# A change to a kernel

A Trainium2 kernel in raw Bass. Each change is traced through the code before it is run; then its result is given, and at the end why.

## The inputs

From the reference program:

~~~python
D_MODEL = 1024
BATCH = 1
SEQ = 256
DEPTH = 2
GRID_W = 64
CTX_LEN = 256
D_MIX = D_MODEL
HEAD_DIM = 64
CONV_CH = D_MIX // 4
CONV_K = 3
ATT_HEADS = D_MIX // 2 // HEAD_DIM
ATT_KV_HEADS = 2
ATT_GROUP = ATT_HEADS // ATT_KV_HEADS
WINDOW = 128
BLOCK = 128
GLA_HEADS = D_MIX // 4 // HEAD_DIM
GLA_DK = HEAD_DIM
GLA_DV = HEAD_DIM
GLA_RANK = 16
GLA_NORMALIZER = 16.0
GLA_CHUNK = 32
D_FF = ((8 * D_MODEL + 3 * 256 - 1) // (3 * 256)) * 256
N_MOD = 6
ROPE_BASE = 10000.0
EPS = 1e-6
COL_SIZES = (CONV_CH, CONV_CH, CONV_CH,
             ATT_HEADS * HEAD_DIM, ATT_KV_HEADS * HEAD_DIM, ATT_KV_HEADS * HEAD_DIM,
             GLA_HEADS * GLA_DK, GLA_HEADS * GLA_DK, GLA_HEADS * GLA_DV, GLA_HEADS * GLA_DV,
             2 * GLA_RANK)
N_IN = sum(COL_SIZES)
COL_SPLITS = tuple(int(v) for v in np.cumsum(COL_SIZES)[:-1])
N_MEM = 256
MLSTM_HEADS = 4
MLSTM_HEAD_DIM = D_MODEL // 16
MLSTM_WIDTH = MLSTM_HEADS * MLSTM_HEAD_DIM
MLSTM_CHUNK = 64
MLSTM_CONV = 4
def setup_inputs(seed=0):
    out = dict(first_inputs(seed))
    for name, value in second_inputs(seed + 1).items():
        if name != "x":
            out[name + "_2"] = value
    return out
def setup_inputs(seed=0):
    import zlib
    import numpy as np
    out = dict(_drawn_inputs(seed))
    spreads = {}
    factors = {'attn_sink': 3.886,
     'gla_norm_g': 3.989,
     'mlstm_b_i_2': 51.435,
     'conf_ln_b_2': 3.094,
     'norm_xattn_w_2': 3.54,
     'norm_final_w_2': 8.481,
     'mlstm_norm_w_2': 3.621}
    for name, (base, spread) in spreads.items():
        noise = np.random.default_rng([zlib.crc32(name.encode()), seed]).standard_normal(out[name].shape)
        drawn = base * np.exp(spread * noise) if base else spread * noise
        out[name] = __import__('jax').numpy.asarray(drawn.astype(out[name].dtype))
    for name, factor in factors.items():
        out[name] = (out[name] * factor).astype(out[name].dtype)
    return out
~~~

## The kernel

This version passes the check below. Parts that the changes do not touch are left out, as marked.

~~~python
from contextlib import ExitStack
import numpy as np
import concourse.bass as bass
from concourse import mybir
F32 = mybir.dt.float32
F32R = mybir.dt.float32r
U8 = mybir.dt.uint8
ALU = mybir.AluOpType
ACT = mybir.ActivationFunctionType
AX = mybir.AxisListType
P = 128
D = 1024
KT = D // P
T = 256
TT = T // P
EPS = 1e-6
DEPTH = 2
FF = 2816
FT = FF // P
HD = 64
N_EXP = 8
# ... lines 22 to 33 left out
def vector_columns():
    at, n = {}, 0
    for layer in range(DEPTH):
# ... lines 37 to 39 left out
    for layer in range(DEPTH):
# ... lines 41 to 44 left out
        at[name, 0] = (n, n + width)
# ... lines 46 to 48 left out
CONST = {}
N_CONST = 0
for _name, _w in (("mean", P), ("pair", 32), ("ident", P), ("head_mean", P), ("tri", P), ("tri_r", P), ("ones", P),
                  ("strict", P), ("rot", P), ("iota", P), ("masks", 7 * P), ("cos", T), ("sin", T)):
# ... lines 53 to 58 stand in the diff
CONV_AT = 7
TAPS = 31
FIRST_SPLITS = (IN_SPLITS, 2 * IN_SPLITS + 4 + 2 * FFN_PIECES)
def stream_kinds():
# ... lines 63 to 66 left out
def split_place(s):
    kinds = stream_kinds()
    at = [n for n, kind in enumerate(kinds) if kind == "split"]
    return at[s] if s < len(at) else s - len(at) + len(kinds)
def build(nc, A, y_out):
    with ExitStack() as ctx:
        place = {"at": -(-nc.sbuf_base // 32) * 32}
        def sb(name, shape, dt=F32, over=None):
            n = int(np.prod(shape[1:])) * (1 if dt == U8 else 4)
            at = place[over] if over else place["at"]
            if not over:
                place[name] = at
                place["at"] += -(-n // 32) * 32
            return nc.alloc_sbuf_tensor_at(name, shape, dt, offset=at)
        xT = sb("xT", [P, KT, 2 * T])
        h_parts = sb("h_parts", [P, 2, KT, 2 * T], F32R)
        a_hi, h_lo = h_parts[:, 0], h_parts[:, 1]
        place["a_hi"], place["h_lo"] = place["h_parts"], place["h_parts"] + KT * 2 * T * 4
        hT = sb("hT", [P, KT, 2 * T], over="h_lo")
        place["a_rest"] = place["a_hi"] + 4 * 2 * T * 4
        turned_probs = sb("turned_probs", [P, 4, 2 * T], over="a_hi")
        gates_now = sb("gates_now", [P, 4, 2 * T], over="a_rest")
        mixT = sb("mixT", [P, KT, 2 * T])
        mix_lo = sb("mix_lo", [P, KT, 2 * T], F32R, over="mixT")
        Z = sb("Z", [P, FT * 2 * T])
        Zr = sb("Zr", [P, FT * 2 * T], F32R, over="Z")
        tok = sb("tok", [P, 4 * 384])
        ring = sb("ring", [P, SLOTS, PIECE])
        ring_lo = sb("ring_lo", [P, SLOTS, PIECE], F32R, over="ring")
# ... lines 96 to 103 stand in the diff
        c_in = sb("c_in", [P, KT * 2])
        c_mat = sb("c_mat", [P, KT, 62])
        sc = sb("sc", [P, 96])
        keys = sb("keys", [P, 4, T])
        overflow = sb("overflow", [P, 1], mybir.dt.int32)
        assert place["at"] <= nc.sbuf_usable_end
        psum = ctx.enter_context(nc.psum_tensor("psum", [P, 8, 512], F32))
        bank = [psum[:, i, :] for i in range(8)]
        Zt = Z[:, :].rearrange("p (f n) -> p f n", n=2 * T)
        hflat = hT[:, :, :].rearrange("p a b -> p (a b)")
# ... lines 114 to 117 left out
        def v(name, layer=0, lo=0, hi=None):
# ... lines 119 to 121 left out
        def sem(name):
            if name not in sems:
                sems[name] = ctx.enter_context(nc.semaphore(name))
            return sems[name]
        def await_next(e, name, n=1):
            k = seen[e.engine, name] = seen.get((e.engine, name), 0) + n
            e.wait_ge(sem(name), k)
        def base(e, name):
            return seen.get((e.engine, name), 0)
        def advance(e, name, n):
            seen[e.engine, name] = base(e, name) + n
# ... lines 133 to 139 left out
        def phase_others(e):
            me = {nc.tensor.engine: "pe", nc.scalar.engine: "act", nc.vector.engine: "dve"}[e.engine]
            for other in ("pe", "act", "dve"):
                if other != me:
                    await_next(e, f"phase_{other}")
# ... lines 145 to 162 left out
        def split_ahead(e, who, more=1, it=0, upto=None):
            wanted[who] = wanted.get(who, AHEAD) + more
            end = wanted[who] if upto is None else min(wanted[who], upto)
            for s in range(splits.get(who, 0), end):
                n = split_place(s)
                raw, hi, lo = ring[:, n % SLOTS, :], ring_hi[:, s % SPLITS, :], ring_lo[:, n % SLOTS, :]
                if who == "act":
# ... lines 170 to 172 left out
                    e.activation(hi, raw, ACT.Copy).then_inc(sem("piece_rounded"), 1)
# ... lines 174 to 177 left out
        def mm(pe, *args, last_of=None, **kw):
            ins = pe.matmul(*args, **kw)
            if last_of:
                ins.then_inc(sem(last_of), 1)
            elif stream["release"]:
                ins.then_inc(sem("piece_used"), 1)
                stream["release"] = False
            return ins
# ... lines 186 to 189 left out
        def pe_products(pe, groups, ready, who=None, late=None, at=range(4), inside=lambda k: None, before=lambda g: None,
# ... lines 191 to 194 left out
            def term(g, k):
# ... lines 196 to 200 left out
                for i, (w, a) in enumerate(((hi, 0), (hi, 1), (lo, 0))):
                    last = k == len(terms) - 1 and i == 2
# ... lines 203 to 228 left out
        def take_products(e, me, groups, who=None, between=lambda g: None, upto=None, at=range(4), held_back=()):
            for g, (_, rows_, n, evs, held) in enumerate(groups):
# ... lines 231 to 237 left out
                for ev in evs:
                    if ev[0] == "copy":
                        _, out, scale, a, b = ev
# ... lines 241 to 265 left out
        def copy(out, n, scale=1.0):
            return [("copy", out, scale, 0, n)]
        def feature_major(outs, a, b, scale=1.0, rows_=P):
# ... lines 269 to 274 left out
        def token_major(outs, first=0, lo=0, n=256, held="new", of=None):
# ... lines 276 to 283 left out
        def pe_mean(pe, b, tiles, n0, n1, last_of="mean_square"):
# ... lines 285 to 301 left out
        def dve_sum_squares(dve, k, n0, n1, last, gained=False):
            dve.wait_ge(sem("squared"), base(dve, "squared") + k + 1)
# ... lines 304 to 310 left out
        def act_square_residual(n):
            def step(act, g):
                if g == 0:
                    act.preload_act_table_set("natural_log_exp_and_others")
                for k in {3: (0, 1), 5: (2, 3), 7: (4, 5, 6, 7)}.get(g, ()):
                    act.wait_ge(sem("product_out_dve"), base(act, "product_out_dve") - g + k)
# ... lines 317 to 325 left out
        def act_rms(act, b, n0, n1, tile=0):
# ... lines 327 to 329 left out
            act.activation(rs, rs, ACT.Exp, scale=-0.5).then_inc(sem("inverse_rms"), 1)
# ... lines 331 to 366 left out
        def dve_later_half(dve, segment, first, ready="late_split"):
# ... lines 368 to 385 left out
        def act_last_norm(act):
            await_next(act, "mean_square")
            link(act, act.activation(rs_last, bank[2][:, 0:T], ACT.Ln, bias=EPS))
            act.activation(rs_last, rs_last, ACT.Exp, scale=-0.5).then_inc(sem("inverse_rms"), 1)
        gained = Z[:, 0:KT * T].rearrange("p (k n) -> p k n", k=KT)
        def dve_last_norm(dve, pre):
# ... lines 392 to 396 left out
            for b in range(4):
                tiles = slice(2 * b, 2 * b + 2)
                dve.tensor_tensor(hT[:, tiles, 0:T], gained[:, tiles, :], rs_last.unsqueeze(1).to_broadcast([P, 2, T]),
                                  ALU.mult).then_inc(sem("y_ready"), 1)
        def act_split_mix(act, tiles, n):
            for k in tiles:
                act.activation(a_hi[:, k, 0:n], mixT[:, k, 0:n], ACT.Copy).then_inc(sem("mix_rounded"), 1)
# ... lines 404 to 411 left out
        def hid(f, part, of=None):
# ... lines 413 to 427 left out
        def pe_ffn(pe, run, off=0, ready="h_split", between=lambda f: None):
            def up(w, f, k):
                last = k == KT - 1
# ... lines 431 to 477 left out
        def act_ffn(act, run, off, gains=None, between=lambda f: None, down_step=lambda j: None):
            act.preload_act_table_set("silu_and_others")
            for f in range(FT + 1):
                if f < FT:
# ... lines 482 to 485 left out
                    act.activation(up_rests(f), up_parts(run, f)[1], ACT.Copy).then_inc(sem("up_rest"), 1)
                if f >= 1:
                    act.wait_ge(sem("hidden_full"), run * FT + f)
                    act.activation(hid(f - 1, 0), hid(f - 1, 1, Z), ACT.Copy).then_inc(sem("hidden_rounded"), 1)
# ... lines 490 to 556 left out
        def pe_attention(pe, pairs, between=lambda i: None, amid=lambda i: None):
# ... lines 558 to 560 left out
            def scores(i):
                if i < n:
# ... lines 563 to 567 left out
                    for j in range(len(p["scores"][0])):
                        for e in range(2):
                            l, r, m = p["scores"][e][j]
                            last = j == len(p["scores"][0]) - 1
# ... lines 572 to 590 left out
            for i in range(n + MIX):
                if i < n and pairs[i].get("late"):
                    turn(i)
                    pe.wait_ge(sem("product_out_act"), base(pe, "product_out_act"))
                    pe.wait_ge(sem("product_out_dve"), base(pe, "product_out_dve"))
# ... lines 596 to 772 left out
        def act_mod_rows(act, m):
            act.wait_ge(sem("mod_sums"), m + 1)
            act.activation(mod_row(m), rows_bank(m), ACT.Copy).then_inc(sem("mod_rows"), 1)
# ... lines 776 to 795 left out
        def act_rows_sum(act, layer, b):
            act.wait_ge(sem("mod_sums"), EARLY + 2 * layer + b + 1)
            act.activation(rows_m[:, b, :], rows_sum(b), ACT.Copy).then_inc(sem("mod_rows"), 1)
# ... lines 799 to 858 left out
        def dve_first_take(dve, k):
# ... lines 860 to 863 left out
            link(dve, dve.scalar_tensor_tensor(a1[:, 0, 0, k, :], modT[:, 0, 8 + k, :], 1.0,
                                               v("norm1", 0, k, k + 1).to_broadcast([P, 2]), ALU.add, ALU.mult))
        def dve_first(dve):
# ... lines 867 to 871 left out
            advance(dve, "squared", KT)
# ... lines 873 to 876 left out
            for k in range(KT):
                await_next(dve, "mod_columns")
                dve_first_take(dve, k)
                for s in range(2):
                    dve_norm_tile(dve, [b1_segment(0, 0, s)], k)
                await_next(dve, "h_rounded")
# ... lines 883 to 889 stand in the diff
                if i == 0:
                    phase_done(pe)
                    phase_others(pe)
# ... lines 893 to 897 left out
        def act_mod_heads(act, layer):
            def step(i):
                if i == 3:
                    act_first_keys(act, layer, gK[0])
                if i == 5:
                    act_first_keys(act, layer, gK[1]).then_inc(sem("level_exp"), 1)
# ... lines 904 to 906 left out
        def b1_segment(layer, which, s, tile=0):
# ... lines 908 to 913 left out
        def pe_context_mean(pe):
            pe.wait_ge(sem("squared"), base(pe, "squared") + 5)
# ... lines 916 to 946 left out
        def act_in_steps(act, layer):
            def step(g):
                if g in (GATES_IN + 1, GATES_IN + 2):
                    act_log_sigmoid(act, Z[:, 1024 * (g - GATES_IN - 1):1024 * (g - GATES_IN)])
                if g == TURNS + 1:
                    await_next(act, "values_turned")
                    act.activation(tok[:, :].rearrange("p (t n) -> p t n", t=4)[:, :, 0:P],
                                   bank[7].rearrange("p (t n) -> p t n", t=4), ACT.Copy).then_inc(sem("values_taken"), 1)
# ... lines 955 to 997 left out
        def b1_pairs(layer):
            pairs = []
            for s in range(2 if layer == 0 else 1):
                for t in range(4):
                    for q in range(TT):
# ... lines 1003 to 1005 left out
                        if s == 0:
                            mask = const("masks", 0, 512) if q == 1 else const("masks", 384, 896)
                        else:
                            mask = const("masks", 128, 384)
                        sinks = [v("sink", layer, h, h + 1) for h in (t, t + 4)]
                        pairs.append(dict(apart=None, turns=None, alone=False, nk=nk, mask=mask, init=sinks, sinks=sinks,
                            scores=[[(Zt[r, 6 + t, at], Zt[r, 10, keys[0]:keys[1]], nk)] for r in HALVES],
                            v=[[tok[:, b * 384 + g * HD:b * 384 + (g + 1) * HD] for b in range(keys[0] // P, keys[1] // P)]
                               for g in range(2)],
                            place=[(r, slice(0, P)) for r in HALVES], out=mixT[:, 2 + t, at]))
            return pairs
        gB = [Zt[:, 18 + 2 * d:20 + 2 * d, :] for d in range(2)]
        gG = mixflat[:, 1024:3072].rearrange("p (t c) -> p t c", t=4)
        from_start = Zt[:, 0:4, :]
        from_end = Zt[:, 18:22, :]
        steps_now = mixflat[:, 1024:3072].rearrange("p (i n) -> p i n", i=4)
        decays = [gates_now[:, :, :], keys[:, :, :]]
        for _l in range(2, 7):
# ... lines 1024 to 1029 stand in the diff
        gK = [from_start[:, 2:4, :], from_end[:, 0:2, :]]
        gQ = [from_end[:, 2:4, :], from_start[:, 0:2, :]]
        gO = psum[:, 0:2, :].rearrange("p b (u c n) -> p c (b u) n", u=2, c=2)
        gD = sc[:, 64:80].rearrange("p (d t c) -> p d t c", d=2, t=4)
        GQ, GK = Zt[:, 11:13, :], Zt[:, 13:15, :]
# ... lines 1035 to 1037 left out
        def pe_gla_gates(pe, layer):
            for t in range(4):
                for d in range(2):
                    ps = bank[4 + 2 * d + t // 2][:, (t % 2) * 256:(t % 2 + 1) * 256]
                    at = slice(32 * d, 32 * d + 17)
# ... lines 1043 to 1061 left out
        def act_gla_edges(act):
            for d in range(2):
                for c in range(2):
                    edge = slice(P - 1, 512, P) if d == 0 else slice(0, 512, P)
                    act.activation(gD[:, d, :, c], gB[d][:, c, edge], ACT.Exp)
        gate_halves = [(gG[:, 2 * i:2 * i + 2, :].rearrange("p t c -> p (t c)"), Z[:, 1024 * i:1024 * (i + 1)])
                       for i in range(2)]
        def dve_gla_gates(dve):
            for half, (g, t_abs) in enumerate(gate_halves):
# ... lines 1071 to 1079 left out
            for g, t_abs in gate_halves:
                await_next(dve, "log1p")
                dve.scalar_tensor_tensor(g, t_abs, -1.0 / 16, g, ALU.mult, ALU.add).then_inc(sem("log_gates"), 1)
        def gla_level(l, buf, n):
            h = 1 << l
# ... lines 1085 to 1142 stand in the diff
                for a, b, d in blocks:
                    for u in range(2):
# ... lines 1145 to 1158 stand in the diff
            for u in range(2):
                await_next(act, "level")
                ins = act.activation(by_halves(keys_now[:, :, at], l)[:, :, :, u, :], by_halves(gK[u][:, :, at], l)[:, :, :, u, :],
                                     ACT.Copy)
            ins.then_inc(sem("level_keys"), 1)
        def dve_gate_steps(dve, layer):
# ... lines 1165 to 1167 left out
            for d in range(2):
                b = gB[d][:, :, 0:n].rearrange("p c (t m) -> p c t m", m=P)
                o = out[:, 1 - d]
                here, last, edge = ((slice(1, P), slice(0, P - 1), slice(0, 1)) if d == 0
                                    else (slice(0, P - 1), slice(1, P), slice(P - 1, P)))
                for c in range(2):
                    dve.tensor_tensor(o[:, c, :, here], b[:, c, :, here], b[:, c, :, last], ALU.subtract)
                ins = dve.tensor_copy(o[:, :, :, edge], b[:, :, :, edge])
            ins.then_inc(sem("level_decay"), 1)
        def act_gate_exp(act, layer):
            n = 2 * T if layer == 0 else T
            await_next(act, "level_decay")
            act.wait_ge(sem("product_out_dve"), base(act, "product_out_dve"))
# ... lines 1181 to 1191 left out
        def dve_merge(dve, layer, l, part):
# ... lines 1193 to 1195 left out
            at = slice(part * n, (part + 1) * n)
            d = decays[l][:, :, part * 2 * nb:(part + 1) * 2 * nb].rearrange("p i (b u) -> p i b u", u=2)
# ... lines 1198 to 1200 left out
            ins = dve.tensor_tensor(lower, lower, d[:, :, :, 1].unsqueeze(3).to_broadcast(wide), ALU.mult)
            if l < LEVELS - 1:
                ins.then_inc(sem("level"), 1)
            return dve.tensor_tensor(upper, upper, d[:, :, :, 0].unsqueeze(3).to_broadcast(wide), ALU.mult)
        def act_gla_levels(act, layer):
            n = 2 * T if layer == 0 else T
# ... lines 1207 to 1215 stand in the diff
                for part in range(2):
                    act_split_mix(act, (2 * l - 4 + part,), n)
                    act_level_keys(act, layer, l, part)
            if layer:
                for d in range(2):
                    for t in (2, 3):
                        edge = t * P + (P - 1 if d == 0 else 0)
                        for c in range(2):
                            ins = act.activation(gK[d][:, c, t * P:(t + 1) * P], gB[d][:, c, t * P:(t + 1) * P], ACT.Exp,
                                                 scale=-1.0, bias=gB[d][:, c, edge:edge + 1])
                    link(act, ins)
                    act.nop().then_inc(sem("key_exp"), 1)
            for part in range(2):
# ... lines 1229 to 1236 stand in the diff
                if i == 0:
                    phase_others(dve)
                if i == 3:
                    await_next(dve, "level_exp")
# ... lines 1241 to 1243 left out
                    dve_block_decays(dve, layer, l)
                if i == end:
                    phase_done(dve)
                    await_next(dve, "level_exp")
# ... lines 1248 to 1279 stand in the diff
            if layer == 0:
                dve_mod_take(dve, 1, levels.start, levels.start, MOD_PIECES)
                dve_mod_take(dve, 1, levels.start, MOD_PIECES, levels.stop)
            else:
# ... lines 1284 to 1288 left out
        def pe_gla_out(pe, layer):
            outs = (0, 1, 2, 3) if layer == 0 else (0, 1)
            def turn(b):
                ready = ((2, 0, 0), (1, 0, 2))[layer][b]
                if ready:
                    await_next(pe, "keys_decayed", ready)
                for j in (2 * b, 2 * b + 1):
                    d, t = STEPS[j]
                    for c in range(2):
                        ins = pe.transpose(kv(j)[:, c * P:(c + 1) * P], gK[d][:, c, t * P:(t + 1) * P],
                                           const("ident"))
                ins.then_inc(sem("keys_turned"), 1)
            def within(ts):
                for t in ts:
                    for h in range(4):
                        mm(pe, gO[(h % 2) * HD:(h % 2 + 1) * HD, h // 2, t, :],
                           tok[:, t * 384 + P + h * HD:t * 384 + P + (h + 1) * HD], gA[:, t, h, :],
                           start=t % 2 == 0 and h < 2, stop=False, skip_group_check=True)
            def step(b):
                await_next(pe, "keys_copied")
                for j in (2 * b, 2 * b + 1):
                    t = STEPS[j][1]
                    for c in range(2):
                        mm(pe, kv(j)[:, c * P:(c + 1) * P], gKt[:, j, c * P:(c + 1) * P],
                           tok[:, t * 384 + P + c * P:t * 384 + P + (c + 1) * P], start=True, stop=True,
# ... lines 1314 to 1319 stand in the diff
            step(1)
            within(outs[2:])
            step(2)
            first = base(pe, "state_first")
            own = base(pe, "state")
            uses = [(i, d) for i in range(3) for d in range(2) if ORDER[d][i + 1] in outs]
            for i, d in uses:
# ... lines 1327 to 1329 left out
                else:
                    pe.wait_ge(sem("state"), own + 2 * (i - 1) + d + 1)
                for c in range(2):
                    for r in range(2):
                        rr = slice(r * HD, (r + 1) * HD)
                        last = (i, d) == uses[-1] and c == 1 and r == 1
                        mm(pe, gO[rr, c, t, :], gS[rr, state(d, i), c, rr], gQ[d][rr, c, t * P:(t + 1) * P],
                           start=False, stop=True, skip_group_check=True, last_of="gla_sum" if last else None)
# ... lines 1338 to 1381 left out
        def act_gla_norm(act, layer):
# ... lines 1383 to 1391 left out
            for c in range(2):
                act.activation(gR[:, c, 0:n], gR[:, c, 0:n], ACT.Exp, scale=-0.5).then_inc(sem("head_rms"), 1)
# ... lines 1394 to 1442 left out
        def act_x_first_squares(act, g):
            if g == 0:
                act.preload_act_table_set("natural_log_exp_and_others")
            for k in {3: (0, 1), 5: (2, 3), 7: (4, 5, 6, 7)}.get(g, ()):
                act.wait_ge(sem("product_out_dve"), base(act, "product_out_dve") - g + k)
                act_square(act, k, 0, 2 * T if k < 6 else T)
        def act_x_first_norm(act):
            act_rms(act, 5, 0, T)
            for k in range(KT):
                act_apply_tile(act, [b1_segment(0, 1, 0)], k)
                if k == 4:
                    for tile in (6, 7):
                        act.wait_ge(sem("product_out_dve"), base(act, "product_out_dve") - 7 + tile)
# ... lines 1456 to 1569 left out
        def act_mixer(act, layer):
            def step(g):
# ... lines 1572 to 1583 left out
                if g == VARS:
                    await_next(act, "head_mean_square")
                    link(act, act.activation(rms2(0), bank[7][:, 0:T], ACT.Ln, bias=EPS, scale=4.0))
                    act.activation(rms2(0), rms2(0), ACT.Exp, scale=-0.5).then_inc(sem("head_rms"), 1)
# ... lines 1588 to 1602 left out
        def dve_taps(dve, layer, first, end):
# ... lines 1604 to 1619 left out
            if end == TAPS:
                dve.wait_ge(sem("tap_added"), done + TAPS)
# ... lines 1622 to 1743 left out
        def act_m_norm(act, layer):
# ... lines 1745 to 1749 left out
            act.activation(both, both, ACT.Exp, scale=-0.5).then_inc(sem("head_rms"), 1)
# ... lines 1751 to 1800 left out
        def pe_value_fill(pe, layer):
# ... lines 1802 to 1805 left out
            def fill(n):
                for g, k in [todo.pop(0) for _ in range(n)]:
# ... lines 1808 to 1813 left out
                    for m, (w, part) in enumerate(((weights[0], 0), (weights[0], 1), (weights[1], 0))):
                        last = k == KT - 1 and m == 2
# ... lines 1816 to 1871 left out
        LG = sc[:, 0:16].rearrange("p (t e) -> p t e", t=2)
# ... lines 1873 to 1900 left out
        def pe_turn_tokens(pe, tiles, added=True):
            for k in tiles:
                if added:
                    pe.wait_ge(sem("product_out_dve"), base(pe, "product_out_dve") - (KT - 1 - k))
# ... lines 1905 to 1936 left out
        def act_router_squares(act, g):
            if g == 0:
                act.preload_act_table_set("natural_log_exp_and_others")
            for tiles in {3: ((0, 1),), 5: ((2, 3),), 7: ((4, 5, 6, 7),)}.get(g, ()):
                for k in tiles:
                    act.wait_ge(sem("product_out_dve"), base(act, "product_out_dve") - g + k)
# ... lines 1943 to 1975 left out
        def dve_router(dve):
# ... lines 1977 to 1979 left out
            for t in range(2):
                other = LG[:, t].unsqueeze(1).to_broadcast([P, N_EXP, N_EXP])
                own = LG[:, t].unsqueeze(2).to_broadcast([P, N_EXP, N_EXP])
# ... lines 1983 to 1997 left out
            dve_places(dve, [slice(0, 1), slice(1, 2)]).then_inc(sem("e_selected"), 1)
# ... lines 1999 to 2025 left out
        def pe_scatter(pe, pre, s, i, blocks):
            pe.wait_ge(sem(pre + "_y_split"), s * 2 + (2 if max(blocks) >= 2 else 1))
# ... lines 2028 to 2072 left out
        def act_gather_gates(act, pre, r, i):
            act.wait_ge(sem(pre + "_gates_turned"), r + 1)
            act.activation(place_t[i], bank[3][:, 0:T], ACT.Copy)
            act.activation(gate_slot[i], bank[3][:, T:T + 2], ACT.Copy).then_inc(sem(pre + "_gates_placed"), 1)
# ... lines 2077 to 2093 left out
        def pe_expert(pe, pre, r, i, it, pair, late_gates=False, final=False):
# ... lines 2095 to 2104 left out
            for j in range(PAIRS):
                if j >= 2:
                    pe.wait_ge(sem(pre + "_full"), r * PAIRS + j - 1)
                for k in range(KT):
# ... lines 2109 to 2112 left out
                    for m, (wp, ap) in enumerate(THREE):
                        last = k == KT - 1 and m == 2
# ... lines 2115 to 2126 left out
            for q in range(2 * FT):
# ... lines 2128 to 2134 left out
                for m, (wp, ap) in enumerate(THREE):
                    last = f == FT - 1 and m == 2
# ... lines 2137 to 2293 left out
        def act_two_norms(act):
# ... lines 2295 to 2297 left out
            act.activation(rs_two, rs_two, ACT.Exp, scale=-0.5).then_inc(sem("inverse_rms"), 1)
# ... lines 2299 to 2313 left out
        def act_mem_root(act, f):
# ... lines 2315 to 2319 left out
            if f == MEM_ROOT:
# ... lines 2321 to 2323 left out
                act.activation(rs_mem, rs_mem, ACT.Exp, scale=-0.5).then_inc(sem("inverse_rms"), 1)
# ... lines 2325 to 2365 left out
        def _(sp):
            sp.dma_start(c_in[:, :], A["c"]).then_inc(sem("c_in"), 16)
            sp.dma_start(cst[:, 0:N_FIRST], A["constants"][:, 0:N_FIRST]).then_inc(sem("consts_in"), 16)
            def load(n, s):
                src = A["stream"][n] if isinstance(n, int) else A["stream"][bass.ds(n, 1)].rearrange("o p c -> (o p) c")
                sp.dma_start(ring[:, s, :], src).then_inc(sem(f"piece_in_{s}"), 16)
            sp.dma_start(xT[:, :, 0:T], A["xT"]).then_inc(sem("x_in"), 16)
            sp.dma_start(xT[:, :, T:2 * T], A["ctxT"]).then_inc(sem("context_in"), 16)
            sp.dma_start(vec[:, :], A["vectors"]).then_inc(sem("vectors_in"), 16)
            for n in (3, 4):
                load(n, n)
            for m in range(IN_Z):
                sp.dma_start(z_piece(m), A["first_mods"][m]).then_inc(sem(f"first_mod_{m}"), 16)
            for n in (0, 1, 2, 5):
                load(n, n)
            for n in range(SLOTS, 2 * SLOTS):
                sp.wait_ge(sem("piece_used"), n - SLOTS + 1)
# ... lines 2383 to 2389 stand in the diff
                for s in range(SLOTS):
                    sp.wait_ge(sem("piece_used"), (r - 1) * SLOTS + s + 1)
                    load(r * SLOTS + s, s)
            for s in range(n_pieces % SLOTS):
                sp.wait_ge(sem("piece_used"), (rounds - 1) * SLOTS + s + 1)
                load(rounds * SLOTS + s, s)
            sp.wait_ge(sem("phase_dve"), EXPERT_PHASES)
            with sp.If(sp.value_load(overflow[0:1, 0:1], min_val=0, max_val=1) > 0):
                again = N_EXP * FFN_PIECES
                with sp.Fori(0, again // SLOTS, 1) as r:
                    for s in range(SLOTS):
                        sp.wait_ge(sem("piece_used"), n_pieces + r * SLOTS + s - SLOTS + 1)
                        load(r * SLOTS + (n_pieces + s - again), (n_pieces + s) % SLOTS)
                sp.wait_ge(sem("y_ready"), 8)
            sp.nop()
            for b in range(4):
                sp.wait_ge(sem("y_ready"), b + 1)
                tiles = slice(2 * b, 2 * b + 2)
                sp.dma_start(y_out[:, tiles, :], hT[:, tiles, 0:T]).then_inc(sem("y_stored"), 16)
            sp.wait_ge(sem("y_stored"), 64)
        @block.tensor
        def _(pe):
            for layer in range(DEPTH):
# ... lines 2413 to 2419 left out
                pe.wait_ge(sem("product_out_dve"), base(pe, "product_out_dve") - 1)
# ... lines 2421 to 2436 left out
            for layer in range(DEPTH):
# ... lines 2438 to 2444 left out
                pe.wait_ge(sem("product_out_act"), base(pe, "product_out_act") - 2)
                heads_before[layer] = base(pe, "heads_out")
                pe_attention(pe, fox_pairs() + mlstm_pairs(), **pe_value_fill(pe, layer))
                pe.wait_ge(sem("neg_max"), base(pe, "neg_max"))
                pe.wait_ge(sem("scores_read"), base(pe, "scores_read"))
# ... lines 2450 to 2454 left out
                pe.wait_ge(sem("product_out_act"), base(pe, "product_out_act"))
                pe.wait_ge(sem("product_out_dve"), base(pe, "product_out_dve"))
# ... lines 2457 to 2656 left out
                    dve.nop()
        @block.gpsimd
        def _(pool):
# ... lines 2660 to 2666 stand in the diff
                for shift in range(4):
                    for q in range(4):
                        pool.dma_start(CPS[32 * shift:32 * shift + 32, 0, q, :],
# ... lines 2670 to 2672 left out
def constants():
    r = np.arange(P)
# ... lines 2675 to 2677 left out
    c["head_mean"] = (r[:, None] // HD == r[None, :] // HD) / HD
# ... lines 2679 to 2682 left out
    c["pair"] = r[:, None] % 32 == np.arange(32)[None, :]
    c["iota"] = np.tile(r + 1, (P, 1))
    rot = np.zeros((P, P))
# ... lines 2686 to 2691 left out
    zero = np.zeros((P, P))
    after = np.where(r[None, :] >= r[:, None], 0.0, NEG)
    upto = np.where(r[None, :] <= r[:, None], 0.0, NEG)
    c["masks"] = np.concatenate([after, zero, zero, zero, upto, zero, zero], 1)
    inv = np.float32(10000.0) ** (-np.arange(16, dtype=np.float32) / np.float32(16))
    t = np.arange(T)
    pos = np.stack([t // 64, t % 64]).astype(np.float32)
    ch = r % HD
    ang = pos[ch // 32] * inv[ch % 16][:, None]
    c["cos"], c["sin"] = np.cos(ang), np.sin(ang)
# ... lines 2702 to 2713 stand in the diff
    return w.reshape(k // P, P, n // width, width).transpose(2, 1, 0, 3).reshape(-1, P, PIECE)
def ffn_pieces(gate, up, down):
    g = gate.reshape(KT, P, FT, P).transpose(2, 1, 0, 3)
    u = up.reshape(KT, P, FT, P).transpose(2, 1, 0, 3)
# ... lines 2718 to 2723 left out
def conv_piece(w):
    out = np.zeros((4, 32, 2, 4, 8, 32), np.float32)
    for tap in range(TAPS):
# ... lines 2727 to 2735 left out
def kernel(**inputs):
# ... lines 2737 to 2740 left out
    first = i["w_mod"][0][:, 0:2 * D].reshape(D, 2, KT, P).transpose(0, 2, 1, 3).reshape(D, 2 * D)
# ... lines 2742 to 2801 left out
    consts, level_masks = constants()
# ... lines 2803 to 2810 left out
    A = {}
    for name, a in arrays.items():
        A[name] = nc.dram_tensor(f"in_{name}", a.shape, mybir.dt.from_np(a.dtype), kind="ExternalInput").ap()
# ... lines 2814 to 2818 left out
~~~

## The check

Each version is built for the chip and then run in the instruction-level simulator with its race detector on. The run must end, and the outputs must be finite and agree with the reference within bounds. A version can fail by a data race, a semaphore race, a deadlock, NaN or inf, wrong values, a read of memory that it has not written, or a refusal by the build. The simulator fills memory that was never written with NaN and refuses most reads of bytes that still belong to an earlier tile.

## Change 1, to the kernel above

~~~diff
--- before.py
+++ after.py
@@ -53,6 +53,8 @@
     CONST[_name] = (N_CONST, N_CONST + _w)
     N_CONST += _w
 LEVELS = 7
+BLOCK = 32
+BLOCK_LEVELS = 5
 N_FIRST = CONST["pair"][1]
 WINDOWS = (MOD_PIECES, 2 * MOD_PIECES - EARLY - MOD_PIECES)
 IN_SPLITS = 11
@@ -96,8 +98,8 @@
         ring_hi = sb("ring_hi", [P, SPLITS, PIECE], F32R)
         cst = sb("cst", [P, N_CONST])
         vec = sb("vec", [P, N_VEC])
-        lvl_mask = sb("lvl_mask", [P, LEVELS, P], U8)
-        other_w = sb("other_w", [P, DEPTH, TAPS], over="lvl_mask")
+        lvl_mask = sb("lvl_mask", [P, BLOCK_LEVELS, BLOCK], U8)
+        other_w = sb("other_w", [P, DEPTH, TAPS])
         gate_w = sb("gate_w", [64, DEPTH, 256])
         modT = sb("modT", [P, DEPTH, 48, 2])
         a1 = sb("a1", [P, DEPTH, 2, KT, 2])
@@ -883,7 +885,7 @@
                 dve_rest_tile(dve, [b1_segment(0, 0, 0), b1_segment(0, 0, 1)], k, "h_split")
         def dve_level_masks(dve):
             dve.wait_ge(sem("rest_in"), 48)
-            dve.tensor_copy(lvl_mask[:, :, :].rearrange("p l n -> p (l n)"), Z[:, 20 * 2 * T:20 * 2 * T + LEVELS * P])
+            dve.tensor_copy(lvl_mask[:, :, :].rearrange("p l n -> p (l n)"), Z[:, 20 * 2 * T:20 * 2 * T + BLOCK_LEVELS * BLOCK])
         def pe_mod_heads(pe, layer):
             n = len(IN_HEADS[layer])
             def step(i):
@@ -1024,6 +1026,7 @@
             _at = 3100 + 4 * (T - (2 * T >> (_l - 1)))
             decays.append(hflat[:, _at:_at + 4 * (2 * T >> _l)].rearrange("p (i n) -> p i n", i=4))
         gA = hflat[:, 0:2048].rearrange("p (t h n) -> p t h n", t=4, h=4)
+        gA_blocks = hflat[:, 2048:2560].rearrange("p (u w n) -> p u w n", u=2, n=BLOCK)
         keys_now = Zt[:, 4:6, :]
         gKt = Z[:, 2048:3584].rearrange("p (j n) -> p j n", j=6)
         gS = Z[:, 3584:5120].rearrange("p (i c n) -> p i c n", i=6, c=2)
@@ -1085,58 +1088,57 @@
             x = buf[:, :, 0:n].rearrange("p c (b u h) -> p c b u h", u=2, h=h)
             return x[:, :, :, 0, :], x[:, :, :, 1, :]
         def gram(t, h):
-            return bank[2 * (t % 3) + h % 2][:, (2 * (t // 3) + h // 2) * P:(2 * (t // 3) + h // 2 + 1) * P]
+            return bank[2 * (t % 2) + h % 2][:, (2 * (t // 2) + h // 2) * P:(2 * (t // 2) + h // 2 + 1) * P]
         def grams(t):
-            half = t // 3 * 2 * P
-            return psum[:, 2 * (t % 3):2 * (t % 3) + 2, half:half + 2 * P].rearrange("p u (v n) -> p u v n", v=2)
+            half = t // 2 * 2 * P
+            return psum[:, 2 * (t % 2):2 * (t % 2) + 2, half:half + 2 * P].rearrange("p u (v n) -> p u v n", v=2)
         def by_bank(t):
             return gA[:, t].rearrange("p (v u) n -> p u v n", v=2)
+        def block_banks(i):
+            return 2 + 2 * (i % 2)
+        def block_grams(i, nt):
+            b = block_banks(i)
+            return psum[:, b:b + 2, 256:256 + nt * 2 * BLOCK].rearrange("p u (w n) -> p u w n", n=BLOCK)
+        def blocks_kept(nt):
+            return gA_blocks[:, :, 0:2 * nt, :]
+        def halves_of(nt):
+            return range(0, nt // 2), range(nt // 2, nt)
         def in_level(layer, l):
             n = len(IN_LEVELS[layer])
             return IN_LEVELS[layer][l * n // 4:(l + 1) * n // 4] if l < 4 else ()
+        def pe_blocks(pe, i, tiles, keys_at, queries_at):
+            for t in tiles:
+                for c in range(2):
+                    at = 256 + (2 * t + c) * BLOCK
+                    for a in range(0, P, BLOCK):
+                        for u in range(2):
+                            r = slice(u * HD, (u + 1) * HD)
+                            mm(pe, bank[block_banks(i) + u][a:a + BLOCK, at:at + BLOCK],
+                               keys_at[r, c, t * P + a:t * P + a + BLOCK], queries_at(t, r, c, a), start=True, stop=True,
+                               last_of="grams" if (t, c, a, u) == (tiles[-1], 1, P - BLOCK, 1) else None)
         def pe_gla_levels(pe, layer):
-            tiles = range(4 if layer == 0 else 2)
+            nt = 4 if layer == 0 else 2
             rd = base(pe, "gram_read")
-            for t in tiles:
-                if t == min(2, tiles[-1]):
-                    phase_others(pe)
-                if t == 3:
-                    pe.wait_ge(sem("gram_read"), rd + 1)
-                for h in range(4):
-                    r = slice((h % 2) * HD, (h % 2 + 1) * HD)
-                    mm(pe, gram(t, h), GK[r, h // 2, t * P:(t + 1) * P],
-                       GQ[r, h // 2, t * P:(t + 1) * P], start=True, stop=True,
-                       last_of="grams" if h == 3 else None)
-            nt = len(tiles)
-            for l in range(LEVELS):
-                if l == MASKED:
-                    advance(pe, "level", 4 * (MASKED - 1))
-                for t in tiles:
-                    if t % (nt // 2) == 0:
-                        if 1 <= l < MASKED:
-                            await_next(pe, "level_keys")
-                        else:
-                            await_next(pe, "level", 2 if l else 1)
-                    if t == 3 and l < MASKED - 1:
-                        pe.wait_ge(sem("gram_read"), rd + (l + 1) * nt + 1)
-                    elif t == 0 and l < MASKED:
-                        pe.wait_ge(sem("gram_read"), rd + (l + 1) * nt)
-                    elif l < MASKED - 1:
-                        pe.wait_ge(sem("gram_read"), rd + l * nt + t + 1)
-                    if l >= MASKED:
-                        pe_direct(pe, l, t)
-                        continue
-                    for h in range(4):
-                        r = slice((h % 2) * HD, (h % 2 + 1) * HD)
-                        at = slice(t * P, (t + 1) * P)
-                        mm(pe, gram(t, h), (keys_now if l else GK)[r, h // 2, at], queries_now(l, t, r, h // 2), start=True, stop=True,
-                           last_of="grams" if h == 3 else None)
+            for tiles in halves_of(nt):
+                pe_blocks(pe, 0, tiles, GK, lambda t, r, c, a: GQ[r, c, t * P + a:t * P + a + BLOCK])
+            phase_others(pe)
+            for l in range(BLOCK_LEVELS):
+                if l:
+                    pe.wait_ge(sem("gram_read"), rd + l)
+                for tiles in halves_of(nt):
+                    await_next(pe, "level_keys" if l else "level")
+                    pe_blocks(pe, l + 1, tiles, keys_now if l else GK, lambda t, r, c, a: queries_now(l, t, r, c, a))
                 for m in in_level(layer, l):
                     pe_mod_add(pe, layer, 1, m)
+            advance(pe, "level", 4 * (BLOCK_LEVELS - 1))
+            for l in range(BLOCK_LEVELS, LEVELS):
+                for tiles in halves_of(nt):
+                    await_next(pe, "level", 2)
+                    for t in tiles:
+                        pe_direct(pe, l, t, t == tiles[-1])
             pe_columns_of(pe, layer, 1)
-            await_next(pe, "gram_read", nt * (1 + MASKED))
-        MASKED = 5
-        def pe_direct(pe, l, t):
+            await_next(pe, "gram_read", 1 + BLOCK_LEVELS)
+        def pe_direct(pe, l, t, last):
             w = 1 << l
             blocks = [(lo + d * w, lo + (1 - d) * w, d) for lo in range(0, P, 2 * w) for d in range(2)]
             for c in range(2):
@@ -1145,14 +1147,14 @@
                         r = slice(u * HD, (u + 1) * HD)
                         mm(pe, gram(t, 2 * c + u)[a:a + w, b:b + w], gK[d][r, c, t * P + a:t * P + a + w],
                            gQ[d][r, c, t * P + b:t * P + b + w], start=True, stop=True,
-                           last_of="grams" if (c, a, u) == (1, blocks[-1][0], 1) else None)
+                           last_of="grams" if last and (c, a, u) == (1, blocks[-1][0], 1) else None)
         def by_halves(x, l):
             return x.rearrange("p c (b u h) -> p c b u h", u=2, h=1 << l)
-        def queries_now(l, t, r, c):
+        def queries_now(l, t, r, c, a):
             h = 1 << l
-            first = Zt[r, c, t * P:(t + 1) * P]
+            first = Zt[r, c, t * P + a:t * P + a + BLOCK]
             (step, n), _ = first.ap
-            return bass.AP(first.tensor, first.offset, [[step, n], [2 * h, P // (2 * h)], [20 * 2 * T + h, 2], [1, h]])
+            return bass.AP(first.tensor, first.offset, [[step, n], [2 * h, BLOCK // (2 * h)], [20 * 2 * T + h, 2], [1, h]])
         def act_level_keys(act, layer, l, part):
             n = T if layer == 0 else P
             at = slice(part * n, (part + 1) * n)
@@ -1207,9 +1209,8 @@
             nt = n // P
             gr = base(act, "grams")
             advance(act, "level", 2)
-            for t in range(nt):
-                act.wait_ge(sem("grams"), gr + t + 1)
-                act.activation(by_bank(t), grams(t), ACT.Copy, scale=2.0).then_inc(sem("gram_read"), 1)
+            act.wait_ge(sem("grams"), gr + 2)
+            act.activation(blocks_kept(nt), block_grams(0, nt), ACT.Copy, scale=2.0).then_inc(sem("gram_read"), 1)
             for part in range(2):
                 act_level_keys(act, layer, 1, part)
             for l in (2, 3):
@@ -1229,8 +1230,12 @@
                 act_level_keys(act, layer, 4, part)
                 act_split_mix(act, (4 + part,), n)
             act_rows_sum(act, layer, 1)
-            advance(act, "level", 4 * (LEVELS - MASKED))
-            advance(act, "grams", nt * (1 + LEVELS))
+            for part, tiles in enumerate(halves_of(nt)):
+                act.wait_ge(sem("grams"), gr + 2 * LEVELS + part + 1)
+                for t in tiles:
+                    act.activation(by_bank(t), grams(t), ACT.Copy).then_inc(sem("gram_read"), 1)
+            advance(act, "level", 4 * (LEVELS - BLOCK_LEVELS))
+            advance(act, "grams", 2 * (1 + LEVELS))
         def dve_levels_ahead(dve, layer):
             end = len(b1_pairs(layer)) + 1
             def step(i):
@@ -1248,32 +1253,35 @@
                     for part in range(2):
                         dve.nop().then_inc(sem("level"), 1)
             return step
-        def halves_of(nt):
-            return range(0, nt // 2), range(nt // 2, nt)
         def dve_gla_levels(dve, layer):
             n = 2 * T if layer == 0 else T
             nt = n // P
             gr = base(dve, "grams")
-            own = base(dve, "gram_read")
             for l in range(LEVELS):
-                mask = lvl_mask[:, min(l, MASKED - 1), :].unsqueeze(1).unsqueeze(1).to_broadcast([P, 2, 2, P])
                 for part in range(2):
-                    order = ((1,), (2, 3, 0)) if l == LEVELS - 1 and nt == 4 else halves_of(nt)
-                    for t in order[part]:
-                        dve.wait_ge(sem("grams"), gr + nt * (l + 1) + t + 1)
-                        if MASKED - 1 <= l < LEVELS - 1:
-                            continue
-                        dve.wait_ge(sem("gram_read"), own + (nt * l + t + 1 if l < MASKED else nt * MASKED))
-                        dve.copy_predicated(by_bank(t), mask, grams(t)).then_inc(sem("gram_read"), 1)
+                    dve.wait_ge(sem("grams"), gr + 2 * (l + 1) + part + 1)
                     dve_merge(dve, layer, l, part).then_inc(sem("level" if l < LEVELS - 1 else "keys_decayed"), 1)
+                if l < BLOCK_LEVELS:
+                    await_next(dve, "gram_read")
+                    mask = lvl_mask[:, l, :].unsqueeze(1).unsqueeze(1).to_broadcast([P, 2, 2 * nt, BLOCK])
+                    dve.copy_predicated(blocks_kept(nt), mask, block_grams(l + 1, nt)).then_inc(sem("gram_read"), 1)
                 if l == 3 and layer:
                     await_next(dve, "key_exp", 2)
                     for d in range(2):
                         late = gK[d][:, :, T:2 * T]
                         ins = dve.tensor_tensor(late, late, GK[:, :, T:2 * T], ALU.mult)
                     ins.then_inc(sem("keys_decayed"), 1)
-            advance(dve, "grams", nt * (1 + LEVELS))
-            advance(dve, "gram_read", nt * (1 + MASKED))
+            await_next(dve, "gram_read")
+            own = base(dve, "gram_read")
+            for part, tiles in enumerate(halves_of(nt)):
+                dve.wait_ge(sem("gram_read"), own + (part + 1) * len(tiles) + part)
+                for a in range(0, P, BLOCK):
+                    r, w = slice(a, a + BLOCK), slice(2 * tiles.start, 2 * tiles.stop)
+                    out = gA[r, tiles.start:tiles.stop, :, a:a + BLOCK].rearrange("p t (v u) n -> p u (t v) n", u=2)
+                    ins = dve.tensor_copy(out, gA_blocks[r, :, w, :])
+                ins.then_inc(sem("gram_read"), 1)
+            advance(dve, "gram_read", nt + 2)
+            advance(dve, "grams", 2 * (1 + LEVELS))
             heads, levels = IN_HEADS[layer], IN_LEVELS[layer]
             await_next(dve, "mod_columns", 2)
             dve_mod_take(dve, 0, heads.start, heads.start, heads.stop)
@@ -1314,6 +1322,7 @@
                            last_of="state_step" if j % 2 and c == 1 else None)
             turn(0)
             turn(1)
+            await_next(pe, "gram_read", len(outs) + 2)
             within(outs[0:2])
             turn(2)
             step(0)
@@ -2383,7 +2392,7 @@
                 load(n, n % SLOTS)
                 if n == SLOTS:
                     sp.dma_start(cst[:, N_FIRST:N_CONST], A["constants"][:, N_FIRST:N_CONST]).then_inc(sem("rest_in"), 16)
-                    sp.dma_start(Z[:, 20 * 2 * T:20 * 2 * T + LEVELS * P], A["level_masks"]).then_inc(sem("rest_in"), 16)
+                    sp.dma_start(Z[:, 20 * 2 * T:20 * 2 * T + BLOCK_LEVELS * BLOCK], A["level_masks"]).then_inc(sem("rest_in"), 16)
                     sp.dma_start(gate_w[:, :, :], A["gate_w"]).then_inc(sem("rest_in"), 16)
             rounds = n_pieces // SLOTS
             with sp.Fori(2, rounds, 1) as r:
@@ -2660,7 +2669,6 @@
             for layer in range(DEPTH):
                 pool_sinks(pool, b1_pairs(layer), layer * B1_PHASES // DEPTH + 1)
             pool.dma_start(xT[:, :, T:2 * T], A["memT"]).then_inc(sem("mem_in"), 16)
-            pool.wait_ge(sem("keys_decayed"), 5)
             pool.dma_start(other_w[:, :, :], A["other_taps"]).then_inc(sem("taps_in"), 16)
             for layer in range(DEPTH):
                 pool.wait_ge(sem("product_out_dve"), gated_outs[layer])
@@ -2702,12 +2710,11 @@
     out = np.zeros((P, N_CONST), np.float32)
     for name, (a, b) in CONST.items():
         out[:, a:b] = c[name]
-    lv = np.zeros((P, LEVELS, P), np.float32)
-    s, q = r[:, None], r[None, :]
-    for l in range(LEVELS):
+    lv = np.zeros((P, BLOCK_LEVELS, BLOCK), np.float32)
+    s, q = r[:, None] % BLOCK, np.arange(BLOCK)[None, :]
+    for l in range(BLOCK_LEVELS):
         same = (s >> (l + 1)) == (q >> (l + 1))
         lv[:, l] = same & (((s >> l) & 1) != ((q >> l) & 1))
-    lv[:, 4] = (s >> 4) != (q >> 4)
     return out, lv.reshape(P, -1)
 def by_columns(w, width=256):
     k, n = w.shape
~~~

### Trace

1. Hunks in order.
   - Module: adds `BLOCK = 32`, `BLOCK_LEVELS = 5`.
   - SBUF: `lvl_mask` becomes [P,5,32] U8; `other_w` gets its own bytes.
   - `dve_level_masks`: copies 160 columns of Z.
   - `gA_blocks`: new view of `hflat[:, 2048:2560]`.
   - `gram`/`grams`: `t % 3` becomes `t % 2`, so banks 0-3. New `block_banks`, `block_grams`, `blocks_kept`, `halves_of`, `pe_blocks`.
   - `pe_gla_levels`, `pe_direct`, `queries_now`: block products, fewer `grams` increments, new waits.
   - `act_gla_levels`: one early copy, and final copies of `grams(t)`.
   - `dve_gla_levels`: block predication, then copies of diagonal blocks.
   - `pe_gla_out`: adds a `gram_read` wait. The SP mask DMA shrinks, the pool wait on `keys_decayed` goes, `constants()` builds smaller masks.

2. SBUF and masks. `lvl_mask` falls from 896 to 160 bytes and `other_w` takes 248 bytes padded to 256, so the total shrinks. With no overlay, the removed `pool.wait_ge(sem("keys_decayed"), 5)` guards nothing visible. The host array has 5*32 = 160 columns, and the DMA and the DVE copy both use 160. `rest_in` still receives three increments of 16, so 48 holds.

3. Is the block mathematics complete? Product 0 fills every 32x32 diagonal block with 2.0 times the gram; levels 0 to 4 overwrite all pairs with s != q inside 32. In `queries_now` at l = 4, h = 16 and `BLOCK // (2 * h)` = 1, giving 16 columns from each of two planes: 32. Level 5 writes the off-diagonal 32 blocks, level 6 the off-diagonal 64 blocks. ACT copies whole grams, including diagonal blocks not rewritten in this stage; DVE then replaces those in `gA[r, ..., a:a + BLOCK]`. Their older PSUM contents come from unprinted code, so their finiteness is not settled here, but they do not survive in gA.

4. Shapes. `blocks_kept(4)` is [P,2,8,32]; `block_grams(i,4)` spans columns 256:512 of two banks, same shape; nt = 2 gives [P,2,4,32]. The index w = 2t+c agrees on both sides. In the final copy, (t v) has strides 512 and 256 with v of size 2, so it merges; each side is [32,2,2*len(tiles),32]. Output partitions start at 0, 32, 64, 96, and the two row tiles u = 0, 1 go to different banks; the Trainium skill's PSUM page says that different row tiles cannot access the same PSUM bank at the same time.

5. Does `gA_blocks` overlap neighbours? gA ends at 2048, the blocks end at 2560, and the first listed decay starts at 3100. The printed ranges are disjoint; other users of hflat are not all printed.

6. `grams` counts. Each `pe_blocks` call increments once, at (tiles[-1],1,96,1). Product 0 gives 1, 2; level 0 gives 3, 4; level 4 gives 11, 12; direct level 5 gives 13, 14; level 6 gives 15, 16. DVE waits `gr + 2 * (l + 1) + part + 1`, giving 3, 4, ..., 15, 16. Both advances are 2*8 = 16. These agree.

7. `level` and `gram_read` counts. PE takes two `level` increments at l = 0, advances 16 for the four increments of each merge l = 0..3, and then takes 2 per half for merges 4 and 5. `gram_read`: ACT 1, DVE 5, then ACT nt, DVE 2. PE's `await_next(pe, "gram_read", 1 + BLOCK_LEVELS)` takes 6, and the later wait takes nt+2. With nt = 4, DVE's final waits are own+2 (two ACT copies) and own+5 (four copies and its own one). ACT's final copies need grams 15, which follows merge 5, itself behind DVE's level-4 predication, so the first six increments precede them. No cycle appears in these printed waits: PE at l = 1 waits on ACT's copy, which needs only grams 2.

8. Block banks. Product i uses banks 2,3 when i is even and 4,5 when odd. Before product l+1, PE waits `rd + l`: product 2 waits for ACT's read of product 0, product 3 for DVE's read of product 1. Product 4 sits in banks 2,3 and is read by DVE at l = 3; direct level 5 writes bank 2 for t = 1 only after merge 4's `level`, which follows that read on the FIFO DVE queue. Product 5 sits in banks 4,5, away from the direct grams. This alternation closes.

9. Now the direct grams at layer 0, nt = 4. `return bank[2 * (t % 2) + h % 2]` places t = 0 and t = 2 in banks 0,1 and t = 1 and t = 3 in banks 2,3; `t // 2` selects only the column half. At l = 6 PE runs tiles (0,1), posting grams 15, then tiles (2,3), posting 16. ACT does `act.wait_ge(sem("grams"), gr + 2 * LEVELS + part + 1)`: for part 0 that is 15, then it reads `grams(0)` in banks 0,1 and `grams(1)` in banks 2,3. Can PE be writing tiles 2 and 3 there at that time?

10. PE's only wait before l = 6, part 1 is `await_next(pe, "level", 2)`, met by DVE's merge of l = 5, part 1. That merge waits for grams 14, posted before level 6 part 0 started. Neither ACT nor `gram_read` takes part. The `gram_read` wait stands after the level loop and asks only for 6, reached before ACT's final copies. So PE starts `pe_direct(pe, 6, 2, ...)` into banks 0,1 while ACT, released at 15, reads columns 0:256 of the same banks. ACT's preceding `act_rows_sum` waits on `mod_sums`, whose increment is not printed; even a late ACT would not be ordered against these writes by a wait in PE, nor does ACT wait for 16 before part 0.

11. Do different columns excuse it? The Trainium skill's PSUM page says two engines on one bank and quadrant collide even at disjoint columns, with wrong reads. ACT reads all four quadrants, and level 6 writes 64-partition halves covering all four. The removed code sequenced this: `order = ((1,), (2, 3, 0))` postponed the read of tile 0 until after tile 3 in its shared banks. The new code has no such postponement.

12. Layer 1: nt = 2, halves (0) and (1). Tile 0 uses banks 0,1 and tile 1 uses banks 2,3, so ACT reading tile 0 meets no write of tile 1. The fault is confined to layer 0.

13. Remaining place: `turn(0)` and `turn(1)` now precede the new `gram_read` wait and write `kv(j)`, while ACT may still be copying banks 0-3. The definition of `kv` is left out, so no finding rests on it. `within` writes gO in banks 0,1 after the wait and is covered.

14. The counts, shapes and space close. The first fault met is at layer 0, level 6: ACT reads of grams 0 and 1 against PE writes of grams 2 and 3 in the same banks, with no wait between. The forecast is a race report for a PSUM bank conflict.

Verdict before the run: it fails with a data race (chance of passing: 10 in 100).

### Result

The version failed with a data race.

~~~text
PsumBankConflict: PSUM bank conflict (core 0): PE WRITE(psum) and the earlier Activation READ(psum) both use PSUM bank 0, partitions 0-31, and nothing orders them: the earlier instruction is Activation instruction #179 and engine PE is only synchronized with Activation instructions through #176.
Prior Instruction I-18068 : ACT Activation wait:S[grams]>=15 out=[dt.float32@hT_51_set:[[4096, 128], [128, 2], [256, 2], [1, 128]]] in=[dt.float32@psum_set:[[4096, 128], [512, 2], [1, 256]], 0, 1, 0] func=ActivationFunctionType.Copy  update:S[gram_read]++1
Current Instruction I-2068 :  PE Matmult wait:S[level]>=26 out=[dt.float32@psum_set+320:[[4096, 64], [1, 64]]] in=[dt.float32@Z_56_set+10560:[[11264, 64], [1, 64]], dt.float32@Z_56_set+1280:[[11264, 64], [1, 64]]] start_tensor_calc=True stop_tensor_calc=True tile_size=(64, 64) tile_position=(0, 0) 
~~~

## Trying a fix

Steps 9 to 11 found this fault. The message's Activation read, released by grams>=15, is `grams(0)` in banks 0 and 1. The PE write at psum column 320, released by level>=26, is `pe_direct(pe, 6, 2, ...)` in bank 0, which no wait orders against that read.

~~~diff
--- before.py
+++ after.py
@@ -1231,8 +1231,7 @@
                 act_split_mix(act, (4 + part,), n)
             act_rows_sum(act, layer, 1)
-            for part, tiles in enumerate(halves_of(nt)):
-                act.wait_ge(sem("grams"), gr + 2 * LEVELS + part + 1)
-                for t in tiles:
-                    act.activation(by_bank(t), grams(t), ACT.Copy).then_inc(sem("gram_read"), 1)
+            act.wait_ge(sem("grams"), gr + 2 * LEVELS + 2)
+            for t in range(nt):
+                act.activation(by_bank(t), grams(t), ACT.Copy).then_inc(sem("gram_read"), 1)
             advance(act, "level", 4 * (LEVELS - BLOCK_LEVELS))
             advance(act, "grams", 2 * (1 + LEVELS))
~~~

Waiting for the sixteenth `grams` puts every direct product before ACT's first final read. PE needs none of ACT's final copies to reach it, and the `gram_read` count of the final stage stays nt + 2, so no cycle or miscount appears. Two risks remain: `kv(j)` is unprinted and `turn(0)` and `turn(1)` precede the new PE wait, and in layer 1 product 0 now writes banks 2 and 3 before `phase_others(pe)`. Passing is somewhat more likely than not. Chance of passing: 62 in 100.

The patched version passed the check.

The run confirms that the repaired order passes; the patched version was not run on a chip. The patch cures the fault: ACT reads only after all direct products. It gives up ACT's overlap with the last half of level 6, which layer 1, with its tiles in separate banks, did not need to lose. The forecast's worries about `kv(j)` and layer 1's product 0 raised no finding; no run tested either alone.

## Why change 1 failed

The rule is in the message and the Trainium skill's PSUM page: two engines in one bank and quadrant collide even at disjoint columns, with error 1004 and mostly wrong reads. Before the change, `order = ((1,), (2, 3, 0))` held the read of tile 0 until tile 3, in the same banks, was written. On a chip the collision occurs when the two accesses overlap in time (not run).

The trace in hindsight. Steps 9 and 10 decided it, and both hold. Two side remarks were false: step 1 lists `halves_of` as new, though the diff only moves it, and step 3 says that the older contents of the diagonal blocks come from unprinted code, though at layer 0 tile 3's lie in columns 256 to 511 of banks 2 and 3, which the printed block product 4 filled. The recount agrees: 15 and 16 for `grams`, 6 for the early `gram_read`, 26 for the last `level` wait, and 416 bytes for mask plus `other_w` against 896. Step 11 rightly named what protected the passing kernel. Steps 3, 5, 10 and 13 touched left-out lines (older PSUM contents, other users of `hflat`, `mod_sums`, `kv`) and rested no finding on them. The patched version leaves those lines as they were, and the check raised no objection there; that settles nothing about a chip.

To carry over. When a change regroups PSUM tiles so that one semaphore count releases a whole half to a reader, list the banks and quadrants of each half. Where the producer's next half writes a bank and quadrant that the reader reads, even at disjoint columns, check that a wait puts one access wholly before the other.
